# A change to a kernel

A Trainium2 kernel in Tile. Each change is traced through the code before it is run; then its result is given, and at the end why.

## The inputs

From the reference program:

~~~python
D_MODEL = 2048
BATCH = 1
SEQ = 256
DEPTH = 1
A_HEADS = 16
A_KV_HEADS = 4
A_HEAD_DIM = 64
A_GROUP = A_HEADS // A_KV_HEADS
WINDOW = 128
A_BLOCK = 128
A_Q_WIDTH = A_HEADS * A_HEAD_DIM
A_KV_WIDTH = A_KV_HEADS * A_HEAD_DIM
N_BUCKETS = 32
MAX_DISTANCE = 128
B_HEADS = 4
B_KEY_DIM = 128
B_VAL_DIM = 256
B_QK_WIDTH = B_HEADS * B_KEY_DIM
B_V_WIDTH = B_HEADS * B_VAL_DIM
B_GATE_RANK = 16
B_GATE_TAU = 16.0
B_CHUNK = 64
D_FF = -(-(8 * D_MODEL) // (3 * 256)) * 256
EPS = 1e-6
NEG_INF = -1e30
IN_SPLITS = (A_Q_WIDTH, A_KV_WIDTH, A_KV_WIDTH,
             B_QK_WIDTH, B_QK_WIDTH, B_V_WIDTH, B_GATE_RANK, B_V_WIDTH,
             D_MODEL, D_MODEL)
IN_WIDTH = sum(IN_SPLITS)
CHUNK = 64
Q_BLOCK = 128
ROPE_THETA = 500000.0
N_MEM = 256
MLA_HEADS = 8
MLA_NOPE = 128
MLA_ROPE = 64
MLA_V = 128
MLA_Q_LORA = 512
MLA_KV_LORA = 256
DSA_HEADS = 8
DSA_HEAD_DIM = 128
DSA_ROT = DSA_HEAD_DIM // 4
IDX_HEADS = 16
IDX_DIM = 64
IDX_ROT = IDX_DIM // 4
TOPK_MAX = 256
X_HEADS = 4
def setup_inputs(seed=0):
    out = dict(first_inputs(seed))
    for name, value in second_inputs(seed + 1).items():
        if name != "x":
            out[name + "_2"] = value
    return out
def setup_inputs(seed=0):
    import zlib
    import numpy as np
    out = dict(_drawn_inputs(seed))
    spreads = {}
    factors = {'sinks': 4.952,
     'gla_norm_g': 3.458,
     'g_cq_2': 8.0,
     'g_ckv_2': 8.0,
     'g_cross_2': 8.0,
     'g_mem_2': 8.0,
     'g_mlp_2': 9.563,
     'g_final_2': 7.934}
    for name, (base, spread) in spreads.items():
        noise = np.random.default_rng([zlib.crc32(name.encode()), seed]).standard_normal(out[name].shape)
        drawn = base * np.exp(spread * noise) if base else spread * noise
        out[name] = __import__('jax').numpy.asarray(drawn.astype(out[name].dtype))
    for name, factor in factors.items():
        out[name] = (out[name] * factor).astype(out[name].dtype)
    return out
~~~

## The kernel

This version passes the check below. Parts that the changes do not touch are left out, as marked.

~~~python
from contextlib import ExitStack
import concourse.bass as bass
import concourse.tile as tile
from concourse import mybir
from concourse._compat import with_exitstack
F32 = mybir.dt.float32
F32R = mybir.dt.float32r
I32 = mybir.dt.int32
AF = mybir.ActivationFunctionType
ALU = mybir.AluOpType
AX = mybir.AxisListType
P = 128
S = 256
D = 2048
# ... lines 15 to 25 stand in the diff
PI_LIM = 3.1415925
EVEN_FIRST = (0, 2, 1, 3)
class Act:
    def __init__(self, h, l):
        self.pages = [t for _, _, t in h + l]
        self.h, self.l = h, l
    @staticmethod
    def part(parts, k, n):
        for k0, m, t in parts:
            if k0 <= k and k + n <= k0 + m:
                return t[:, k - k0 : k - k0 + n]
        raise IndexError(k)
    def hi(self, k, n=1):
# ... lines 39 to 47 stand in the diff
    tc: tile.TileContext,
    x, norm_mix_g, w_in, sinks, rel_bias, w_gate_up, b_gate, gla_norm_g, w_proj_a, w_proj_b,
    w_out, norm_ffn_g, w_ffn_gate, w_ffn_up, w_ffn_down, norm_final_g, mem_2, positions_2,
    g_mix_2, w_in_2, g_cq_2, g_ckv_2, w_qb_2, w_kvb_2, w_out_2, g_cross_2, g_mem_2, w_q_cross_2,
    w_k_cross_2, w_v_cross_2, w_o_cross_2, g_mlp_2, w_up_2, w_down_2, g_final_2,
    consts, consts_b, out,
):
    nc = tc.nc
    PS = bass.MemoryType.PSUM
    cst = ctx.enter_context(tc.tile_pool(name="cst", bufs=1))
    pages = ctx.enter_context(tc.tile_pool(name="pages", bufs=1))
    bits = ctx.enter_context(tc.tile_pool(name="bits", bufs=1))
    halves = ctx.enter_context(tc.tile_pool(name="halves", bufs=1))
# ... lines 61 to 68 stand in the diff
    free_h = [f"Q{i}" for i in range(NHALF)]
    free_b = [f"B{i}" for i in range(NBIT)]
    low = [NPAGE, NHALF, NBIT]
# ... lines 72 to 78 stand in the diff
        low[:] = [min(a, len(b)) for a, b in zip(low, (free_p, free_h, free_b))]
# ... lines 80 to 96 stand in the diff
            while k < kt:
                n = min(8, kt - k)
                if n <= 4 or not free_p:
                    n = min(n, 4)
                    got.append((k, n, half(f"{nm}{k}", [P, n, S], F32R)))
                else:
                    got.append((k, n, page(f"{nm}{k}", [P, n, S], F32R)))
                k += n
            return got
# ... lines 106 to 113 stand in the diff
    def later(lag, fn):
        pending.append([lag, fn])
    pending = []
    def dense(W, c0, cn, kts, act, jobs, k_off=0, ka=0, src=None, pool=None, first=True, last=True, hold=None, groups=None, evac=None):
        hold = {} if hold is None else hold
        k0 = 0
        for kn in groups or [KG] * (kts // KG):
            if src is None:
                r0 = (k_off + k0) * P
# ... lines 123 to 131 stand in the diff
                for i in range(kn):
                    k = k0 + i
                    end = last and k == kts - 1
                    def three(dst, bk, tok, cols, tr):
                        xh, xl = a.hi(ka + k)[:, 0], a.lo(ka + k)[:, 0]
                        if tok is not None:
                            xh, xl = xh[:, tok], xl[:, tok]
                        wh, wl = hi[:, i, cols], lo[:, i, cols]
                        for j, (u, v) in enumerate(((xh, wh), (xh, wl), (xl, wh)) if not tr else ((xh, wh), (xl, wh), (xh, wl))):
                            st = bk not in seen
                            seen.add(bk)
                            nc.tensor.matmul(
                                dst, lhsT=v if tr else u, rhs=u if tr else v,
                                start=st, stop=end and j == 2, skip_group_check=True,
                            )
                    for kind, off, n, b in jobs:
                        if kind == "N":
                            for t in range(2):
                                if b is None:
# ... lines 151 to 153 left out
                                three(dst, bk, slice(t * P, (t + 1) * P), slice(off, off + n), False)
                        else:
                            for f in range(n // P):
                                g = f if b is None else 2 * b + f
                                dst = acc[:, g // 2, (g % 2) * S : (g % 2 + 1) * S]
                                three(dst, g // 2, None, slice(off + f * P, off + (f + 1) * P), True)
            prog.append(("U", Unit(s, kn, cn, mm, pool is not None and (k0 // KG) % 2 == pool)))
            k0 += kn
# ... lines 162 to 167 stand in the diff
    def sched(u, *steps):
        for gap, fn in steps:
            u += gap
            after.setdefault(int(u), []).append(fn)
        return u
# ... lines 173 to 188 stand in the diff
                else:
                    h = wspl.tile([P, KG, 512], F32R, tag="whi", name="whi")
                    l = wspl.tile([P, KG, 512], F32R, tag="wlo", name="wlo")
                hv = h[:, : u.kn, : u.cn]
# ... lines 193 to 211 stand in the diff
            i += 1
            for p in list(pending):
                p[0] -= 1
                if p[0] <= 0:
                    pending.remove(p)
                    p[1]()
        assert not after and not pending
    def hilo(src, hi, lo, scale=None):
        if scale is None:
            nc.scalar.activation(out=hi, in_=src, func=AF.Copy)
            nc.vector.tensor_sub(out=lo, in0=src, in1=hi.bitcast(F32))
        else:
            nc.scalar.activation(out=hi, in_=src, func=AF.Copy, scale=scale)
            nc.vector.scalar_tensor_tensor(out=lo, in0=src, scalar=scale, in1=hi.bitcast(F32), op0=ALU.mult, op1=ALU.subtract)
    def to_act(src, dst, k, gain=None):
        if gain is None:
            pt = bank("pt", [P, 2, S])
            for a in range(2):
                for t in range(2):
                    nc.tensor.transpose(pt[:, a, t * P : (t + 1) * P], src(t, k + a), ident)
            hilo(pt, dst.hi(k, 2), dst.lo(k, 2))
            return
        for a in range(2):
            pt = bank("pt", [P, S])
# ... lines 236 to 241 stand in the diff
            for t in range(2):
                nc.tensor.transpose(pt[:, a, t * P : (t + 1) * P], src(t, a), ident)
        nc.scalar.activation(out=dst, in_=pt, func=AF.Copy)
    def square_sum(src, acc, n=512):
        j = junk.tile([P, 512], F32, tag="junk", name="junk")
        nc.scalar.activation(out=j[:, :n], in_=src, func=AF.Square, accum_out=acc)
    def rstd(ss, n, dst):
        shape = list(ss.shape)
        v = small("var", shape)
        nc.vector.tensor_scalar(out=v, in0=ss, scalar1=1.0 / n, scalar2=EPS, op0=ALU.mult, op1=ALU.add)
        nc.gpsimd.tensor_tensor(out=dst, in0=v, in1=mhalf[:, : shape[1]], op=ALU.pow)
    def bcast_a(r, scale=1.0):
        dg = bit("dg", [P, 2, P])
        for t in range(2):
            nc.vector.tensor_scalar(out=dg[:, t], in0=ident, scalar1=r[:, t : t + 1], scalar2=scale, op0=ALU.mult, op1=ALU.mult)
        diags.append(dg)
    def bcast_b(dst):
        dg = diags.pop(0)
        pb = bank("pb", [P, S])
        nc.tensor.matmul(pb, lhsT=ones, rhs=dg.rearrange("p t f -> p (t f)"), start=True, stop=True)
        nc.vector.tensor_copy(dst, pb)
        free(dg)
    diags = []
    def scaled(acc, r, dst, n=512):
        nc.scalar.activation(out=dst[:, 0], in_=acc[:, 0, :n], func=AF.Copy, scale=r[:, 0:1])
# ... lines 267 to 273 stand in the diff
    lmat, umat = con[:, 2 * P : 3 * P], con[:, 3 * P : 4 * P]
    ind = con[:, 4 * P : 4 * P + 2]
    invf = con[:, 4 * P + 2 : 4 * P + 58]
    gr = cst.tile([16, P], F32, name="gr")
    gains = cst.tile([P, 102], F32, name="gains")
# ... lines 279 to 282 left out
    st = cst.tile([P, 64], F32, name="st")
    G_MIX, G_FFN, G_MIX2, G_CROSS, G_MEM, G_MLP, G_CQ, G_CKV = 0, 16, 32, 48, 64, 80, 96, 100
    glist = [(norm_mix_g, 16), (norm_ffn_g, 16), (g_mix_2, 16), (g_cross_2, 16), (g_mem_2, 16), (g_mlp_2, 16), (g_cq_2, 4), (g_ckv_2, 2)]
    env = {}
    w1, w2 = w_in[0], w_in_2[0]
    def start(load, split):
        xs = [half(f"x{c}", [P, 2, 512]) for c in range(4)]
# ... lines 290 to 336 left out
        def fn():
            if c == 0:
                env["ssx"] = small("ssx", [P, 2, 4])
            for t in range(2):
                square_sum(env["xs"][c][:, t], env["ssx"][:, t, c : c + 1])
            free(env["xs"][c])
# ... lines 343 to 349 left out
    def attn(nh, nk, score, pv_lhs, out_hi, out_lo, add=None, sink=None, mask=False, parity=False, per=None, order=(0, 1, 2, 3)):
        h = {}
        per = per or 512 // nk
        def a1():
            s = half("p", [P, nh, nk])
            nm = small("nm", [P, nh])
            den = small("den", [P, nh])
            bks = []
            for j0 in range(0, nh, per):
                ps = bank("sc", [P, per, nk])
# ... lines 360 to 363 left out
                if add is not None:
                    nc.vector.tensor_tensor(out=s[:, j0 : j0 + per], in0=ps, in1=add(j0, per), op=ALU.add)
                    src = s[:, j0 : j0 + per]
                else:
                    src = ps
# ... lines 369 to 383 left out
        def a2():
            s = h["p"]
            pT = half("pT", [P, nk // P, nh, P])
            for c in range(nk // P):
                pt = bank("ptr", [P, nh, P])
# ... lines 389 to 428 left out
        def fn(acc):
            if j == 0:
                env["qaT"] = page("qaT", [P, 8, S])
            for b in range(2):
                nc.vector.scalar_tensor_tensor(
                    out=env["qaT"][:, j * 4 + 2 * b : j * 4 + 2 * b + 2], in0=acc[:, b].rearrange("p (f s) -> p f s", f=2),
                    scalar=0.125, in1=env["Rb"][:, None, :].to_broadcast([P, 2, S]), op0=ALU.mult, op1=ALU.mult)
            if j == 1:
                free(env["Rb"])
# ... lines 438 to 461 left out
    def win_attn(g, b):
# ... lines 463 to 469 left out
        def add(j0, n):
            h = (4 * g + j0 // 2) % 8
            return env["bt"][g // 2][:, h : h + 3 : 2, :nk]
        def pv_lhs(c, j):
            return env["varev"][:, 1 - c if b else 0, g * 64 : (g + 1) * 64]
        tok = slice(b * P, (b + 1) * P)
        return attn(
            4, nk, score, pv_lhs, lambda: env["yaT"].hi(2 * g, 2)[:, :, tok], lambda: env["yaT"].lo(2 * g, 2)[:, :, tok],
            add=add, sink=(sinkb[:, 0, 4 * g : 4 * g + 4], sinkb[:, 1, 4 * g : 4 * g + 4]), parity=True, per=2)
# ... lines 479 to 481 left out
        def fn(acc):
            if name not in env:
                env[name] = get()
            scaled(acc, env["r"], env[name][:, :, off : off + n], n)
        return fn
    def evac_vb(j):
        def fn(acc):
            if j == 0:
                env["vb"] = page("vb", [P, 2, 1024])
            o, n = [(0, 348), (348, 346), (694, 330)][j]
            scaled(acc, env["r"], env["vb"][:, :, o : o + n], n)
            if j == 2:
                gl = small("gl", [P, 2, 16])
                for t in range(2):
                    nc.vector.tensor_scalar_mul(out=gl[:, t], in0=acc[:, t, 330:346], scalar1=env["r"][:, t : t + 1])
                env["gl"] = gl
# ... lines 498 to 554 left out
        def fn():
            if h0 == 0:
                env["qdT"] = half("qdT", [P, 4, S])
                env["kdT"] = half("kdT", [P, 4, S])
            to_T(lambda t, a: env["qb"][:, t, (h0 + a) * P : (h0 + a + 1) * P], env["qdT"][:, h0 : h0 + 2])
            to_T(lambda t, a: env["kdec"][:, t, (h0 + a) * P : (h0 + a + 1) * P], env["kdT"][:, h0 : h0 + 2])
            if h0 == 2:
                free(env["qb"], env["kdec"])
        return fn
    def gla_att():
        at = half("attT", [P, 2, 4, P])
        nc.vector.memset(at, 0.0)
        for t in range(2):
            pa = bank("pa", [P, 4, P])
            tok = slice(t * P, (t + 1) * P)
# ... lines 570 to 574 left out
    def gla_state(h):
        def fn():
# ... lines 577 to 582 left out
            for n in range(3):
                r0 = (n % 2) * 64
# ... lines 585 to 592 left out
    def gla_out(h):
        def fn():
# ... lines 595 to 599 left out
            for t in range(2):
                nc.tensor.matmul(po[:, t], lhsT=env["attT"][:, t, h], rhs=vb[:, t, hv], start=True, stop=False, skip_group_check=True)
                for n in (2 * t, 2 * t + 1):
                    if n:
                        r0 = (n % 2) * 64
# ... lines 605 to 614 left out
    def gla_silu(t):
        def fn():
# ... lines 617 to 619 left out
            for c in range(2):
                cs = slice(c * 512, (c + 1) * 512)
                sg = half("sgo", [P, 512])
# ... lines 623 to 636 left out
        def fn():
            if k == 0:
                env["ybT"] = new_act("ybT", 8)
            to_act(lambda t, kk: env["vb"][:, t, kk * P : (kk + 1) * P], env["ybT"], k)
            if k == 6:
                free(env["vb"])
        return fn
    def evac_ga(j):
        def fn(acc):
            if j == 0:
                env["mg"] = [page("mg0", [P, D]), page("mg1", [P, D])]
            for t in range(2):
                nc.scalar.activation(out=env["mg"][t][:, j * 512 : (j + 1) * 512], in_=acc[:, t], func=AF.Sigmoid, scale=env["r"][:, t : t + 1])
        return fn
    def evac_pa(j):
        def fn(acc):
            for t in range(2):
                m = env["mg"][t][:, j * 512 : (j + 1) * 512]
                nc.vector.tensor_tensor(out=m, in0=m, in1=acc[:, t], op=ALU.mult)
        return fn
    def evac_gb(j):
        def fn(acc):
            env["sgb"] = half("sgb", [P, 2, 512])
            for t in range(2):
                nc.scalar.activation(out=env["sgb"][:, t], in_=acc[:, t], func=AF.Sigmoid, scale=env["r"][:, t : t + 1])
        return fn
    def evac_pb(j):
        def fn(acc):
# ... lines 665 to 667 left out
            for t in range(2):
                m = mg[t][:, j * 512 : (j + 1) * 512]
                nc.vector.tensor_tensor(out=sgb[:, t], in0=sgb[:, t], in1=acc[:, t], op=ALU.mult)
                nc.vector.tensor_tensor(out=m, in0=m, in1=sgb[:, t], op=ALU.add)
# ... lines 672 to 674 left out
            def tr(k, lastk):
                def g():
                    to_act(lambda t, kk: mg[t][:, kk * P : (kk + 1) * P], env["mT"], k)
                    if lastk:
                        free(*mg)
                return g
# ... lines 681 to 692 stand in the diff
                for t in range(2):
                    make(j, t, acc, h[t][:, j * 512 : (j + 1) * 512])
                for t in range(2):
# ... lines 696 to 702 stand in the diff
        s2 = small("s2", [P, 2])
        nc.vector.reduce_sum(out=s2, in_=env[ssname], axis=AX.X)
        rstd(s2, D, st[:, col : col + 2])
        return st[:, col : col + 2]
    def load_x(j):
        def fn():
            xr = half("xr", [P, 2, 512])
            nc.gpsimd.dma_start(xr, x[0, :, j * 512 : (j + 1) * 512].rearrange("(t p) f -> p t f", p=P))
            env[f"xr{j}"] = xr
        return fn
    def make_h1(j, t, acc, dst):
        xr = env[f"xr{j}"]
# ... lines 715 to 746 stand in the diff
            for t in range(2):
                d = env["h"][t][:, j * 512 : (j + 1) * 512]
                nc.vector.tensor_tensor(out=d, in0=d, in1=acc[:, t], op=ALU.add)
            if j == 3:
                free(env["ffT"])
        return fn
    def make_h2(j, t, acc, dst):
        nc.vector.tensor_tensor(out=dst, in0=dst, in1=acc[:, t], op=ALU.add)
# ... lines 755 to 757 left out
        nc.vector.tensor_tensor(out=dst, in0=dst, in1=env["gf"][:, j * 512 : (j + 1) * 512], op=ALU.mult)
        if j == 3 and t == 1:
            free(env["gf"], env["ffT"])
    res_h2 = residual("u2T", G_MIX2, "ssx2", make_h2)
    def load_gf():
        env["gf"] = page("gf", [P, D])
# ... lines 764 to 782 left out
    def rope_table(i):
        def fn():
            ang = env["ang"]
            kk = small("kk", [P, 2, 56])
# ... lines 787 to 812 left out
        def fn(acc):
            if j == 0:
                r_two()
                env["ck"] = page("ck", [P, 2, 832])
            scaled(acc, env["r"], env["ck"][:, :, j * 416 : (j + 1) * 416], 416)
# ... lines 818 to 835 left out
        def fn():
            ck = env["ck"]
            if i == 0:
                env["cqT"] = new_act("cqT", 4)
                env["ckvT"] = new_act("ckvT", 2)
            if i < 2:
                to_act(lambda t, kk: ck[:, t, kk * P : (kk + 1) * P], env["cqT"], 2 * i, G_CQ)
            else:
                to_act(lambda t, kk: ck[:, t, 512 + kk * P : 512 + (kk + 1) * P], env["ckvT"], 0, G_CKV)
# ... lines 845 to 852 left out
    def krope_b():
        kr2 = env["kr2"]
        env["krT"] = bit("krT", [P, S])
        pt = bank("ptk", [P, S])
# ... lines 857 to 861 left out
        def fn(acc):
            if j == 0:
                env[name] = page(name, [P, 8, S])
            for b in range(2):
                nc.vector.tensor_tensor(
                    out=env[name][:, j * 4 + 2 * b : j * 4 + 2 * b + 2], in0=acc[:, b].rearrange("p (f s) -> p f s", f=2),
                    in1=env[Rn][:, None, :].to_broadcast([P, 2, S]), op=ALU.mult)
# ... lines 869 to 876 left out
        def fn():
            to_T(lambda t, a: env["qr"][:, t, (2 * i + a) * P : (2 * i + a + 1) * P], env["qrT"][:, 2 * i : 2 * i + 2])
            if i == 1:
                free(env["qr"])
        return fn
    def evac_mv(j):
        def fn(acc):
            if j == 0:
                env["mv"] = page("mv", [P, 2, 1024])
            scaled(acc, st[:, 30:32], env["mv"][:, :, j * 512 : (j + 1) * 512])
            if j == 1:
                free(env["cqT"], env["ckvT"], env["Rq"], env["Rkv"])
        return fn
    def mla_attn(g, qt):
        nk = P * (qt + 1)
        tok = slice(qt * P, (qt + 1) * P)
# ... lines 893 to 909 left out
        def fn(acc):
            if j == 0:
                env["qi"] = page("qi", [P, 2, 1024])
                env["kiw"] = half("kiw", [P, 2, 144])
            if j < 2:
                scaled(acc, env["r"], env["qi"][:, :, j * 368 : (j + 1) * 368], 368)
            else:
                scaled(acc, env["r"], env["qi"][:, :, 736:1024], 288)
                for t in range(2):
                    nc.vector.tensor_scalar_mul(out=env["kiw"][:, t, 64:144], in0=acc[:, t, 288:368], scalar1=env["r"][:, t : t + 1])
# ... lines 920 to 928 left out
    def idx_k():
        kiw = env["kiw"]
        env["kiT"] = bit("kiT", [P, S])
        pt = bank("pti", [P, S])
# ... lines 933 to 937 left out
        def fn():
            if i == 0:
                env["qiT"] = page("qiT", [P, 8, S])
            to_T(lambda t, a: env["qi"][:, t, (2 * i + a) * P : (2 * i + a + 1) * P], env["qiT"][:, 2 * i : 2 * i + 2])
            if i == 3:
                free(env["qi"])
        return fn
    def idx_score(qt, h0):
        nk = P * (qt + 1)
        per = 512 // nk
        def fn():
            if h0 == 0:
                env["isc"] = bit("isc", [P, S])
            tok = slice(qt * P, (qt + 1) * P)
            for par in range(2):
                ps = bank("psi", [P, per, nk])
# ... lines 954 to 989 left out
        def fn(acc):
            env[f"vd{j}"] = half("vd", [P, 2, 512])
            scaled(acc, env["r"], env[f"vd{j}"])
        return fn
    def evac_qk(name, j, sc):
        def fn(acc):
# ... lines 996 to 1003 left out
            def tr(i):
                def g():
                    to_T(lambda t, a: t_[:, t, (2 * i + a) * P : (2 * i + a + 1) * P], env[f"{name}{j}"][:, 2 * i : 2 * i + 2])
                    if i == 1:
                        free(t_)
                return g
# ... lines 1010 to 1013 left out
    def dsa_attn(g, qt):
        nk = P * (qt + 1)
        tok = slice(qt * P, (qt + 1) * P)
        def score(j, dst):
            nc.tensor.matmul(dst, lhsT=env[f"qd{g}"][:, j, tok], rhs=env[f"kd{g}"][:, j, :nk], start=True, stop=True)
        def add(j0, n):
            return env["sel"][:, qt, :nk][:, None, :].to_broadcast([P, n, nk])
# ... lines 1021 to 1032 left out
        def fn():
            if c == 0:
                env["ssm"] = cst.tile([P, 2, 4], F32, name="ssm")
                env["memT"] = new_act("memT", 16)
            m = half("mem", [P, 2, 512])
            nc.gpsimd.dma_start(m, mem_2[0, :, c * 512 : (c + 1) * 512].rearrange("(t p) f -> p t f", p=P))
            env[f"mem{c}"] = m
# ... lines 1040 to 1053 left out
        def fn(acc):
            env[name] = half(name, [P, 4, S])
            for b in range(2):
                nc.vector.tensor_tensor(
                    out=env[name][:, 2 * b : 2 * b + 2], in0=acc[:, b].rearrange("p (f s) -> p f s", f=2),
                    in1=env[Rn][:, None, :].to_broadcast([P, 2, S]), op=ALU.mult)
# ... lines 1060 to 1064 left out
        def fn():
            env[name] = bit(name, [P, S])
            bcast_b(env[name])
        return fn
    def evac_vx(i):
        def fn(acc):
            if i == 0:
                env["vx"] = half("vx", [P, 2, 512])
                env["xoT"] = new_act("xoT", 4)
            scaled(acc, st[:, 40:42], env["vx"][:, :, i * 256 : (i + 1) * 256], 256)
            if i == 1:
                free(env["memT"])
        return fn
    def cross_attn(qt):
        tok = slice(qt * P, (qt + 1) * P)
# ... lines 1080 to 1083 left out
    def cross_pv(h0, get):
        def fn():
# ... lines 1086 to 1092 left out
            hilo(po, env["xoT"].hi(h0, 2), env["xoT"].lo(h0, 2))
# ... lines 1094 to 1096 left out
    def make_x4(j, t, acc, dst):
        nc.vector.tensor_tensor(out=dst, in0=dst, in1=acc[:, t], op=ALU.add)
    res_x4 = residual("x4T", G_MLP, "ssx4", make_x4)
    def evac_wide(j, first):
        def fn(acc):
            if first:
                env["r"] = rnorm("ssx4", 48)
            if j == 0:
                env["ffT"] = new_act("ffT", 16)
            u = half("u", [P, 2, 512])
# ... lines 1107 to 1113 stand in the diff
        env["gfin"] = page("gfin", [P, D])
        row_bc(env["gfin"], g_final_2.rearrange("(o d) -> o d", o=1))
    def last_sums(j, t, acc):
        if "ssx5" not in env:
            env["ssx5"] = small("ssx5", [P, 2, 4])
        cs = slice(j * 512, (j + 1) * 512)
        d = env["h"][t][:, cs]
        nc.vector.tensor_tensor(out=d, in0=d, in1=acc[:, t], op=ALU.add)
        square_sum(d, env["ssx5"][:, t, j : j + 1])
    def evac_last(j):
        def fn(acc):
            for t in range(2):
                last_sums(j, t, acc)
            if j < 2:
                last_gain(j)
        return fn
    def last_gain(j):
        cs = slice(j * 512, (j + 1) * 512)
        for t in range(2):
            d = env["h"][t][:, cs]
            nc.gpsimd.tensor_tensor(out=d, in0=d, in1=env["gfin"][:, cs], op=ALU.mult)
    def last_chunk():
        W, c0, hold, kept = w_down_2[0], 1536, {}, []
        def mm_half(t, k0, hi, lo):
            acc, a, tok = hold[t], env["ffT"], slice(t * P, (t + 1) * P)
            for i in range(KG):
                xh, xl = a.hi(k0 + i)[:, 0, tok], a.lo(k0 + i)[:, 0, tok]
                for j, (u, v) in enumerate(((xh, hi[:, i]), (xh, lo[:, i]), (xl, hi[:, i]))):
                    nc.tensor.matmul(acc[:, t], lhsT=u, rhs=v, start=k0 + i == 0 and j == 0, stop=k0 + i == 15 and j == 2)
        for k0 in range(0, 16, KG):
# ... lines 1144 to 1154 stand in the diff
            for t in range(2):
                last_sums(3, t, hold[t])
                if t == 0:
                    for k0, hi, lo in kept:
                        mm_half(1, k0, hi, lo)
# ... lines 1160 to 1162 left out
                r = st[:, 52 + t : 53 + t]
                rstd(s2, D, r)
                nc.vector.tensor_tensor(out=h[:, c0:], in0=h[:, c0:], in1=env["gfin"][:, c0:], op=ALU.mult)
                for c in range(4):
                    d = h[:, c * 512 : (c + 1) * 512]
                    if c % 2:
                        nc.scalar.activation(out=d, in_=d, func=AF.Copy, scale=r)
# ... lines 1170 to 1172 left out
        F(finish)
    full = [("N", 0, 512, None)]
    fullT = [("T", 0, 512, None)]
    A = lambda n: (lambda: env[n])
    def attention(u, gap, items, d2=4, d3=2):
# ... lines 1178 to 1196 left out
    for j, (o, n) in enumerate([(2560, 348), (2908, 346), (3254, 346)]):
        dense(w1, o, n, 16, A("uT"), [("N", 0, n, None)], evac=evac_vb(j))
    u = sched(
        U(), (1, gla_gate), (2, gla_log), (4, gla_decay), (1, gla_exp(0)), (2, gla_exp(1)), (3, gla_tr(0)), (1, gla_tr(2)), (3, gla_att))
    for j in range(2):
        dense(w1, 3600 + 512 * j, 512, 16, A("uT"), full, evac=evac_to("og", lambda: page("og", [P, 2, 1024]), 512, 512 * j))
    for h in range(4):
        u = sched(u, (2, gla_state(h)), (3, gla_out(h)))
    u = sched(max(u, U()), (2, gla_silu(0)), (2, gla_silu(1)), (3, gla_yT(0)), (1, gla_yT(2)), (1, gla_yT(4)), (1, gla_yT(6)))
    for j in range(4):
        dense(w1, 4624 + 512 * j, 512, 16, A("uT"), full, evac=evac_ga(j))
        dense(w_proj_a[0], 512 * j, 512, 8, A("yaT"), full, evac=evac_pa(j))
    assert u < U()
    F(lambda: free(env["yaT"]))
    for j in range(4):
        dense(w1, 6672 + 512 * j, 512, 16, A("uT"), full, evac=evac_gb(j))
        dense(w_proj_b[0], 512 * j, 512, 8, A("ybT"), full, evac=evac_pb(j))
    for j in range(4):
        sched(U() - 3, (0, load_x(j)))
# ... lines 1216 to 1229 stand in the diff
    for j in range(2):
        dense(w2, 416 * j, 416, 16, A("u2T"), [("N", 0, 416, None)], evac=evac_ck(j))
    sched(U(), (1, ck_stats), (3, ck_R), (1, ck_tr(0)), (1, ck_tr(1)), (1, ck_tr(2)), (1, krope_a), (4, krope_b))
    for j in range(3):
        dense(w2, 3904 + 368 * j, 368, 16, A("u2T"), [("N", 0, 368, None)], evac=evac_qi(j))
    qbv = w_qb_2[0].rearrange("(k p) (h c) -> k p h c", p=P, c=192)
    kvv = w_kvb_2[0].rearrange("(k p) (h c) -> k p h c", p=P, c=256)
    sched(U(), (2, q_rope), (4, q_rope_tr(0)), (1, q_rope_tr(1)))
    sched(U(), (0, idx_rope), (4, idx_k), (1, idx_tr(0)), (1, idx_tr(1)), (1, idx_tr(2)), (1, idx_tr(3)))
    dense(None, 0, 512, 4, A("cqT"), full, src=heads(qbv, 0, 8, 128, 192), evac=evac_qr)
    for j in range(2):
        dense(None, 0, 512, 4, A("cqT"), fullT, src=heads(qbv, 4 * j, 4, 0, 128), evac=evac_T("qnT", j, "Rq"))
    for j in range(2):
        dense(None, 0, 512, 2, A("ckvT"), fullT, src=heads(kvv, 4 * j, 4, 0, 128), evac=evac_T("knT", j, "Rkv"))
    for j in range(2):
        dense(None, 0, 512, 2, A("ckvT"), full, src=heads(kvv, 4 * j, 4, 128, 256), evac=evac_mv(j))
    u = attention(U() + 1, 2.5, [mla_attn(g, qt) for g in range(2) for qt in range(2)])
# ... lines 1247 to 1279 left out
    c0, c1 = cross_attn(0), cross_attn(1)
# ... lines 1281 to 1307 left out
_OUTS = [((1, 256, 2048), "float32")]
# ... lines 1309 to 1331 left out
def kernel(**inputs):
# ... lines 1333 to 1341 left out
    for name, a in given.items():
        arrays[f"in_{name}_dram"] = a
        args.append(nc.dram_tensor(f"in_{name}_dram", a.shape, _mybir.dt.from_np(a.dtype), kind="ExternalInput").ap())
    for i, (shape, dtype) in enumerate(_OUTS):
        dt = _mybir.dt.from_np(_np.dtype(dtype))
        args.append(nc.dram_tensor(f"out_{i}_dram", shape, dt, kind="ExternalOutput").ap())
# ... lines 1348 to 1350 left out
    got = tuple(r.results[0][f"out_{i}_dram"] for i in range(len(_OUTS)))
    return got[0]
~~~

## The check

Each version is built for the chip and then run in the instruction-level simulator with its race detector on. The run must end, and the outputs must be finite and agree with the reference within bounds. A version can fail by a data race, a semaphore race, a deadlock, NaN or inf, wrong values, a read of memory that it has not written, or a refusal by the build. The simulator fills memory that was never written with NaN and refuses most reads of bytes that still belong to an earlier tile. Tile gives a tile its slot at its first write; tiles of one tag take their slots in the order in which the code first writes them, while other ready work may be reordered; a deadlock over slots is found when the kernel is built.

## Change 1, to the kernel above

~~~diff
--- before.py
+++ after.py
@@ -15,11 +15,11 @@
 EPS = 1e-6
 NEG = -1e30
 KG = 2
-LEAD = 3
+LEAD = 4
 RAWB = 6
 NPAGE = 12
-NHALF = 8
-NBIT = 8
+NHALF = 6
+NBIT = 5
 TWO_PI = 6.283185307179586
 TWO_PI_PARTS = (6.0, 0.28125, 253 / 2**17, TWO_PI - 6.28125 - 253 / 2**17)
 MAGIC = 12582912.0
@@ -39,9 +39,34 @@
         return self.part(self.h, k, n)
     def lo(self, k, n=1):
         return self.part(self.l, k, n)
+class Sums:
+    def __init__(self, kinds, new):
+        self.kinds, self.pages, self.at, last = kinds, [], [], None
+        for i, kind in enumerate(kinds):
+            if kind == "S":
+                t = new(f"sum{i}")
+                self.pages.append(t)
+                self.at.append((t, 0, 4))
+            elif last is None:
+                last = new(f"sum{i}")
+                self.pages.append(last)
+                self.at.append((last, 0, 2))
+            else:
+                self.at.append((last, 4, 2))
+                last = None
+    def parts(self, p):
+        t, o, n = self.at[p]
+        return t[:, o : o + n], t[:, o + n : o + 2 * n]
+class Acc:
+    def __init__(self, tiles):
+        self.tiles = tiles
+    def __getitem__(self, key):
+        return self.tiles[key[1]][(key[0], *(key[2:] or (slice(None),)))]
+class Quad:
+    pass
 class Unit:
-    def __init__(self, src, kn, cn, mm, pool=False, keep=False):
-        self.src, self.kn, self.cn, self.mm, self.pool, self.keep = src, kn, cn, mm, pool, keep
+    def __init__(self, src, kn, cn, mm, pool=False, keep=False, quad=None, part=None):
+        self.src, self.kn, self.cn, self.mm, self.pool, self.keep, self.quad, self.part = src, kn, cn, mm, pool, keep, quad, part
 @with_exitstack
 def kernel_body(
     ctx: ExitStack,
@@ -61,8 +86,8 @@
     wraw = ctx.enter_context(tc.tile_pool(name="wraw", bufs=RAWB))
     wspl = ctx.enter_context(tc.tile_pool(name="wspl", bufs=LEAD + 1))
     sm = ctx.enter_context(tc.tile_pool(name="sm", bufs=4))
-    psa = ctx.enter_context(tc.tile_pool(name="psa", bufs=2, space=PS))
-    pss = ctx.enter_context(tc.tile_pool(name="pss", bufs=4, space=PS))
+    wsum = ctx.enter_context(tc.tile_pool(name="wsum", bufs=2))
+    psum = ctx.enter_context(tc.tile_pool(name="psum", bufs=1, space=PS))
     dram = ctx.enter_context(tc.tile_pool(name="dram", bufs=1, space=bass.MemoryType.DRAM))
     ctx.enter_context(tc.manual_schedule())
     free_p = [f"P{i}" for i in range(NPAGE)]
@@ -72,7 +97,7 @@
     owner = {}
     def take(lst, pool, name, shape, dt):
         if not lst:
-            raise RuntimeError(f"no room for {name}: {sorted((v[1], v[3]) for v in owner.values())}")
+            raise RuntimeError(f"no room for {name}: {sorted((str(v[1]), v[3]) for v in owner.values())}")
         tag = lst.pop(0)
         t = pool.tile(shape, dt, tag=tag, name=name)
         owner[id(t)] = (lst, tag, t, name)
@@ -80,17 +105,43 @@
         return t
     def page(name, shape, dt=F32):
         return take(free_p, pages, name, shape, dt)
+    split_pages = []
     def half(name, shape, dt=F32):
-        return take(free_h, halves, name, shape, dt) if free_h else page(name, shape, dt)
+        if free_h:
+            return take(free_h, halves, name, shape, dt)
+        for sp in split_pages:
+            if sp["free"]:
+                break
+        else:
+            sp = {"page": page(name, [P, 2, 1024]), "free": [0, 1]}
+            split_pages.append(sp)
+        i, n = sp["free"].pop(0), 1
+        for m in shape[1:]:
+            n *= m
+        v = sp["page"][:, i, :n]
+        if dt is not F32:
+            v = v.bitcast(dt)
+        if len(shape) > 2:
+            names = "abcde"[: len(shape) - 1]
+            v = v.rearrange(f"p ({' '.join(names)}) -> p {' '.join(names)}", **dict(zip(names, shape[1:])))
+        v = v[: shape[0]]
+        owner[id(v)] = (sp, i, v, name)
+        return v
     def bit(name, shape, dt=F32):
         return take(free_b, bits, name, shape, dt)
     def free(*ts):
         for t in ts:
-            if isinstance(t, Act):
+            if isinstance(t, (Act, Sums)):
                 free(*t.pages)
             else:
                 lst, tag = owner.pop(id(t))[:2]
-                lst.append(tag)
+                if isinstance(lst, dict):
+                    lst["free"].append(tag)
+                    if len(lst["free"]) == 2:
+                        split_pages.remove(lst)
+                        free(lst["page"])
+                else:
+                    lst.append(tag)
     def new_act(name, kt):
         def parts(nm):
             got, k = [], 0
@@ -106,8 +157,20 @@
         return Act(parts(name + "h"), parts(name + "l"))
     def small(name, shape, dt=F32):
         return sm.tile(shape, dt, tag="s" + str(shape[1:]), name=name)
+    rot, pair = [4, 5, 6, 7], [0]
     def bank(name, shape):
-        return pss.tile(shape, F32, tag="ps", name=name)
+        rot.append(rot.pop(0))
+        return psum.tile(shape, F32, tag=f"b{rot[-1]}", name=name)
+    def new_acc():
+        if len(rot) == 1:
+            rot[:], pair[0] = [4, 5, 6, 7], 0
+        b = 2 * pair[0]
+        pair[0] = 1 - pair[0]
+        return Acc([psum.tile([P, 512], F32, tag=f"b{b + i}", name="acc") for i in range(2)])
+    def new_seven():
+        rot[:] = [7]
+        at = {1: 0, 3: 1, 5: 4, 7: 5, 6: 6, 4: 2, 2: 3}
+        return {i: psum.tile([P, 512], F32, tag=f"b{b}", name="acc") for i, b in at.items()}
     prog = []
     def F(fn):
         prog.append(("F", fn))
@@ -123,9 +186,10 @@
                 s = [(lambda r, kn=kn: r[:, :kn, :cn], W[r0 : r0 + kn * P, c0 : c0 + cn].rearrange("(k p) f -> p k f", p=P))]
             else:
                 s = src(k0, kn)
+            s = [s]
             def mm(hi, lo, k0=k0, kn=kn):
                 if k0 == 0 and first:
-                    hold["acc"] = psa.tile([P, 2, 512], F32, tag="acc", name="acc")
+                    hold["acc"] = new_acc()
                     hold["seen"] = set()
                 acc, seen = hold["acc"], hold["seen"]
                 a = act()
@@ -162,6 +226,79 @@
         if last and evac is not None:
             F(lambda: evac(hold["acc"]))
         return hold
+    def dense2(Wa, ca, Wb, cb, kts, act, sums, kinds, evac):
+        n, hold, last_s = kts // 2, {}, max(i for i, k in enumerate(kinds) if k == "S")
+        assert kinds[0] == "S" and kinds[n - 1] == "C"
+        def blk(W, c, k, m=1):
+            return W[k * P : (k + m) * P, c : c + 512].rearrange("(k p) f -> p k f", p=P)
+        def three(i, a, w, stop=False):
+            g = hold["g"][i]
+            st = i not in hold["seen"]
+            hold["seen"].add(i)
+            for j, (u, v) in enumerate(((a[0], w[0]), (a[0], w[1]), (a[1], w[0]))):
+                nc.tensor.matmul(g, lhsT=u, rhs=v, start=st and j == 0, stop=stop and j == 2, skip_group_check=True)
+        def begin():
+            hold["g"], hold["seen"] = new_seven(), set()
+        for p in range(n):
+            k = 2 * p
+            def q(t, i, k=k):
+                tok, a = slice(t * P, (t + 1) * P), act()
+                return a.hi(k + i)[:, 0, tok], a.lo(k + i)[:, 0, tok]
+            def sm_(i, p=p):
+                h, l = sums().parts(p)
+                return h[:, i], l[:, i]
+            if kinds[p] == "S":
+                qd = Quad()
+                fin = p == last_s
+                def mx(hi, lo, p=p, q=q, sm_=sm_, fin=fin):
+                    if p == 0:
+                        begin()
+                    three(1, q(0, 0), (hi[:, 0], lo[:, 0]), fin)
+                    three(3, sm_(3), (hi[:, 1], lo[:, 1]))
+                def mu(hi, lo, sm_=sm_, fin=fin):
+                    three(5, sm_(0), (hi[:, 0], lo[:, 0]))
+                    three(7, sm_(2), (hi[:, 1], lo[:, 1]), fin)
+                def mv(hi, lo, q=q, sm_=sm_, fin=fin):
+                    three(6, sm_(1), (hi[:, 0], lo[:, 0]), fin)
+                    three(4, q(1, 1), (hi[:, 1], lo[:, 1]))
+                    if fin:
+                        hold["c"] = early(hold["g"])
+                def my(hi, lo, q=q):
+                    three(2, q(0, 1), (hi[:, 0], lo[:, 0]))
+                x = [(lambda r: r[:, 0:1], blk(Wb, cb, k)), (lambda r: r[:, 1:2], blk(Wa, ca, k + 1))]
+                y = [(lambda r: r[:, 0:1], blk(Wa, ca, k)), (lambda r: r[:, 1:2], blk(Wb, cb, k + 1))]
+                for src, kn, mm, part in (([x, y], 2, mx, "x"), ([], 2, mu, "u"), ([], 2, mv, "v"), ([], 1, my, "y")):
+                    prog.append(("U", Unit(src, kn, 512, mm, quad=qd, part=part)))
+            else:
+                end = p == n - 1
+                def ma(hi, lo, q=q, sm_=sm_, end=end):
+                    for i in range(2):
+                        three(5, q(1, i), (hi[:, i], lo[:, i]), end and i == 1)
+                    for i in range(2):
+                        three(3, sm_(i), (hi[:, i], lo[:, i]), end and i == 1)
+                def mb(hi, lo, q=q, end=end):
+                    for i in range(2):
+                        three(2, q(0, i), (hi[:, i], lo[:, i]), end and i == 1)
+                    for i in range(2):
+                        three(4, q(1, i), (hi[:, i], lo[:, i]), end and i == 1)
+                for W, c, mm in ((Wa, ca, ma), (Wb, cb, mb)):
+                    prog.append(("U", Unit([[(lambda r: r, blk(W, c, k, 2))]], 2, 512, mm)))
+        def early(g):
+            c = [half("c0", [P, 2, 512]), half("c1", [P, 2, 512])]
+            nc.scalar.activation(out=c[0][:, 1], in_=g[1], func=AF.Copy)
+            nc.vector.tensor_tensor(out=c[0][:, 0], in0=c[0][:, 1], in1=g[6], op=ALU.add)
+            nc.vector.tensor_tensor(out=c[1][:, 1], in0=c[0][:, 0], in1=g[7], op=ALU.add)
+            return c
+        def finish():
+            g, c = hold["g"], hold["c"]
+            add = lambda out, a, i: nc.vector.tensor_tensor(out=out, in0=a, in1=g[i], op=ALU.add)
+            add(c[0][:, 0], c[0][:, 0], 5)
+            add(c[0][:, 0], c[0][:, 0], 3)
+            add(c[1][:, 0], c[1][:, 1], 5)
+            add(c[0][:, 1], c[0][:, 1], 2)
+            add(c[1][:, 1], c[1][:, 1], 4)
+            evac(c)
+        F(finish)
     after = {}
     def U():
         return sum(kind == "U" for kind, _ in prog)
@@ -173,16 +310,39 @@
     def emit(start):
         us = [e for kind, e in prog if kind == "U"]
         raws, spl = {}, {}
+        ahead = {"next": 0, "raw": 0}
         def load(i):
-            if i < len(us):
+            if i != ahead["next"]:
+                return
+            ahead["next"] += 1
+            raws[i] = []
+            for pieces in us[i].src:
                 r = wraw.tile([P, KG, 512], F32, tag="raw", name="raw")
-                for dst, ap in us[i].src:
+                for dst, ap in pieces:
                     nc.sync.dma_start(dst(r), ap)
-                raws[i] = r
+                raws[i].append(r)
+                ahead["raw"] += 1
+        def load_more():
+            while ahead["next"] < len(us) and ahead["raw"] + len(us[ahead["next"]].src) <= RAWB:
+                load(ahead["next"])
         def split(i):
             if i < len(us):
-                u = us[i]
-                r = raws.pop(i)[:, : u.kn, : u.cn]
+                u, q = us[i], us[i].quad
+                got = raws.pop(i)
+                gone = 1
+                if q is None:
+                    r = got[0]
+                elif u.part == "x":
+                    q.x, q.y = got
+                    q.u = wsum.tile([P, 2, 512], F32, tag="sum", name="wu")
+                    q.v = wsum.tile([P, 2, 512], F32, tag="sum", name="wv")
+                    nc.vector.tensor_tensor(out=q.u, in0=q.x, in1=q.y[:, 0:1].to_broadcast([P, 2, 512]), op=ALU.subtract)
+                    r = q.x
+                elif u.part == "y":
+                    r = q.y[:, 1:2]
+                else:
+                    r, gone = (q.u if u.part == "u" else q.v), 0
+                r = r[:, : u.kn, : u.cn]
                 if u.keep:
                     hl = page("kept", [P, 2, KG, 512], F32R)
                     h, l = hl[:, 0], hl[:, 1]
@@ -193,19 +353,23 @@
                 nc.scalar.activation(out=hv, in_=r, func=AF.Copy)
                 eng = nc.gpsimd if u.pool else nc.vector
                 eng.tensor_tensor(out=l[:, : u.kn, : u.cn], in0=r, in1=hv.bitcast(F32), op=ALU.subtract)
+                if u.part == "x":
+                    nc.vector.tensor_tensor(out=q.v[:, 0], in0=q.x[:, 1], in1=q.u[:, 0], op=ALU.add)
+                    nc.vector.tensor_tensor(out=q.v[:, 1], in0=q.y[:, 1], in1=q.v[:, 0], op=ALU.subtract)
                 spl[i] = (h, l)
+                ahead["raw"] -= gone
         start(load, split)
         for j in range(LEAD):
             if j > 1:
                 split(j)
-            load(j + RAWB)
+            load_more()
         i = 0
         for kind, e in prog:
             if kind == "F":
                 e()
                 continue
             split(i + LEAD)
-            load(i + LEAD + RAWB)
+            load_more()
             e.mm(*spl.pop(i))
             for fn in after.pop(i, ()):
                 fn()
@@ -236,6 +400,29 @@
             for t in range(2):
                 nc.tensor.transpose(pt[:, t * P : (t + 1) * P], src(t, k + a), ident)
             hilo(pt, dst.hi(k + a)[:, 0], dst.lo(k + a)[:, 0], gains[:, gain + k + a : gain + k + a + 1])
+    def to_act_sums(src, dst, sums, k, gain):
+        f = half("f", [P, 4, S])
+        pt = bank("pt", [P, 2, S])
+        for a in range(2):
+            for t in range(2):
+                nc.tensor.transpose(pt[:, a, t * P : (t + 1) * P], src(t, k + a), ident)
+        for a in range(2):
+            nc.scalar.activation(out=f[:, a], in_=pt[:, a], func=AF.Copy, scale=gains[:, gain + k + a : gain + k + a + 1])
+        hilo(f[:, 0:2], dst.hi(k, 2), dst.lo(k, 2))
+        a1, a2 = f[:, 0:2, :P], f[:, 0:2, P:]
+        h, l = sums.parts(k // 2)
+        if sums.kinds[k // 2] == "S":
+            v = f[:, 2:4].rearrange("p a (b s) -> p (a b) s", b=2)
+            stt = nc.vector.scalar_tensor_tensor
+            stt(out=v[:, 0], in0=a2[:, 0], scalar=-1.0, in1=a2[:, 1], op0=ALU.mult, op1=ALU.subtract)
+            nc.vector.tensor_sub(out=v[:, 2], in0=a1[:, 0], in1=a2[:, 0])
+            stt(out=v[:, 1], in0=v[:, 0], scalar=-1.0, in1=a1[:, 0], op0=ALU.mult, op1=ALU.subtract)
+            nc.vector.tensor_sub(out=v[:, 3], in0=a1[:, 1], in1=v[:, 1])
+        else:
+            v = f[:, 2].rearrange("p (b s) -> p b s", b=2)
+            nc.vector.tensor_sub(out=v, in0=a1, in1=a2)
+        hilo(v, h, l)
+        free(f)
     def to_T(src, dst):
         pt = bank("ptT", [P, 2, S])
         for a in range(2):
@@ -267,7 +454,7 @@
         nc.vector.tensor_scalar_mul(out=dst[:, 1], in0=acc[:, 1, :n], scalar1=r[:, 1:2])
     def row_bc(dst, src):
         nc.gpsimd.dma_start(dst, src.to_broadcast(list(dst.shape)))
-    junk = ctx.enter_context(tc.tile_pool(name="junk", bufs=2))
+    junk = ctx.enter_context(tc.tile_pool(name="junk", bufs=1))
     NCON = consts.shape[1]
     con = cst.tile([P, NCON], F32, name="con")
     ident, jrev = con[:, 0:P], con[:, P : 2 * P]
@@ -681,12 +868,14 @@
             for a in range(2):
                 later(2 + a, tr(4 * j + 2 * a, j == 3 and a == 1))
         return fn
-    def residual(name_T, gain, ssname, make):
+    def residual(name_T, gain, ssname, make, kinds=None):
         def evac(j):
             def fn(acc):
                 if j == 0:
                     env[ssname] = small(ssname, [P, 2, 4])
                     env[name_T] = new_act(name_T, 16)
+                    if kinds is not None:
+                        env[name_T + "s"] = Sums(kinds, lambda nm: half(nm, [P, 8, P], F32R))
                 if "h" not in env:
                     env["h"] = [page("h0", [P, D]), page("h1", [P, D])]
                 h = env["h"]
@@ -696,7 +885,11 @@
                     square_sum(h[t][:, j * 512 : (j + 1) * 512], env[ssname][:, t, j : j + 1])
                 for a in range(2):
                     k = 4 * j + 2 * a
-                    later(2 + a, lambda k=k: to_act(lambda t, kk: h[t][:, kk * P : (kk + 1) * P], env[name_T], k, gain))
+                    src = lambda t, kk: h[t][:, kk * P : (kk + 1) * P]
+                    if kinds is None:
+                        later(2 + a, lambda k=k: to_act(src, env[name_T], k, gain))
+                    else:
+                        later(2 + a, lambda k=k: to_act_sums(src, env[name_T], env[name_T + "s"], k, gain))
             return fn
         return evac
     def rnorm(ssname, col):
@@ -715,32 +908,28 @@
         nc.vector.tensor_tensor(out=dst, in0=xr[:, t], in1=acc[:, t], op=ALU.add)
         if t == 1:
             free(xr)
-    res_h1 = residual("zT", G_FFN, "ssh1", make_h1)
-    def evac_gate(j):
-        def fn(acc):
-            if j == 0:
-                env["r"] = rnorm("ssh1", 16)
-            env["sg"] = half("sg", [P, 2, 512])
-            for t in range(2):
-                nc.scalar.activation(out=env["sg"][:, t], in_=acc[:, t], func=AF.Silu, scale=env["r"][:, t : t + 1])
-        return fn
-    def ff_tr(gu, j, lag):
+    kinds_z = "SCCSCSCC"
+    res_h1 = residual("zT", G_FFN, "ssh1", make_h1, kinds_z)
+    def ff_tr(gu, j, lag, gap, gone):
         def tr(a):
             def g():
-                to_act(lambda t, kk: gu[:, t, (kk - 4 * j) * P : (kk - 4 * j + 1) * P], env["ffT"], 4 * j + 2 * a)
+                to_act(lambda t, kk: gu(t)[:, (kk - 4 * j) * P : (kk - 4 * j + 1) * P], env["ffT"], 4 * j + 2 * a)
                 if a == 1:
-                    free(gu)
+                    free(*gone)
             return g
         for a in range(2):
-            later(lag + a, tr(a))
-    def evac_up(j, n):
-        def fn(acc):
+            later(lag + gap * a, tr(a))
+    def evac_gu(j, n, first):
+        def fn(c):
+            if first:
+                env["r"] = rnorm("ssh1", 16)
             if j == 0:
                 env["ffT"] = new_act("ffT", 4 * n)
-            sg = env["sg"]
-            for t in range(2):
-                nc.vector.scalar_tensor_tensor(out=sg[:, t], in0=acc[:, t], scalar=env["r"][:, t : t + 1], in1=sg[:, t], op0=ALU.mult, op1=ALU.mult)
-            ff_tr(sg, j, 1)
+            for t in range(2):
+                nc.scalar.activation(out=c[t][:, 0], in_=c[t][:, 0], func=AF.Silu, scale=env["r"][:, t : t + 1])
+            for t in range(2):
+                nc.vector.scalar_tensor_tensor(out=c[t][:, 0], in0=c[t][:, 1], scalar=env["r"][:, t : t + 1], in1=c[t][:, 0], op0=ALU.mult, op1=ALU.mult)
+            ff_tr(lambda t: c[t][:, 0], j, 4 if j < n - 1 else 3, 2 if j < n - 1 else 1, c)
         return fn
     def evac_down(j):
         def fn(acc):
@@ -1107,7 +1296,7 @@
             for t in range(2):
                 nc.scalar.activation(out=u[:, t], in_=acc[:, t], func=AF.Relu, scale=env["r"][:, t : t + 1])
             nc.vector.tensor_tensor(out=u, in0=u, in1=u, op=ALU.mult)
-            ff_tr(u, j, 2)
+            ff_tr(lambda t: u[:, t], j, 2, 1, [u])
         return fn
     def load_gfin():
         free(env["x4T"])
@@ -1144,11 +1333,11 @@
             def mm(hi, lo, k0=k0):
                 if k0 == 0:
                     for t in range(2):
-                        hold[t] = psa.tile([P, 2, 512], F32, tag="acc", name="acc")
+                        hold[t] = new_acc()
                 kept.append((k0, hi, lo))
                 mm_half(0, k0, hi, lo)
             r0 = (48 + k0) * P
-            src = [(lambda r: r, W[r0 : r0 + KG * P, c0 : c0 + 512].rearrange("(k p) f -> p k f", p=P))]
+            src = [[(lambda r: r, W[r0 : r0 + KG * P, c0 : c0 + 512].rearrange("(k p) f -> p k f", p=P))]]
             prog.append(("U", Unit(src, KG, 512, mm, pool=(k0 // KG) % 2 == 1, keep=k0 < 16 - (LEAD + 1) * KG)))
         def finish():
             last_gain(2)
@@ -1216,14 +1405,14 @@
         dense(w_out[0], 512 * j, 512, 16, A("mT"), full, evac=res_h1(j))
     F(lambda: free(env["mT"]))
     parts = [(0, 4), (4, 4), (8, 3)]
+    zsums = A("zTs")
     for i, (c0, n) in enumerate(parts):
         for j in range(n):
             o = (c0 + j) * 512
-            dense(w_ffn_gate[0], o, 512, 16, A("zT"), full, evac=evac_gate(j if i == 0 else 9))
-            dense(w_ffn_up[0], o, 512, 16, A("zT"), full, evac=evac_up(j, n))
+            dense2(w_ffn_gate[0], o, w_ffn_up[0], o, 16, A("zT"), zsums, kinds_z, evac_gu(j, n, i == 0 and j == 0))
         if i == 2:
             sched(U() - 10, (0, load_gf))
-            F(lambda: free(env["zT"]))
+            F(lambda: free(env["zT"], env["zTs"]))
         for j in range(4):
             dense(w_ffn_down[0], 512 * j, 512, 4 * n, A("ffT"), full, k_off=4 * c0, evac=res_h2(j) if i == 2 else evac_down(j))
     sched(U() - 80, (0, rope_angles), (10, rope_table(0)), (10, rope_table(1)))
~~~

### Trace

1. Hunks in order.
- Constants: `LEAD` 3→4, `NHALF` 8→6, `NBIT` 8→5.
- Classes `Sums`, `Acc`, `Quad`; `Unit` gains `quad`, `part`.
- Pools: `psa`/`pss` become one `psum` pool, bufs=1, tags b0..b7; new `wsum`, tag "sum", bufs 2.
- `half` may cut a page in two; `free` handles such halves.
- `bank`, `new_acc`, `new_seven` choose bank tags.
- `dense` wraps its source in a list; `dense2` computes gate and up together with seven accumulators.
- `emit`: loading by count of raw tiles; `split` forms weight sums.
- `to_act_sums` forms activation sums; junk bufs 2→1.
- `residual` takes `kinds`; `evac_gu` replaces gate and up; `ff_tr` has new arguments; `last_chunk` and the FFN loop follow.

2. Is the algebra right for an "S" pair? Write A11, A12 for token block 0 at k, k+1, and A21, A22 for block 1; B11, B21 for `Wa`, B12, B22 for `Wb`. x=[B12,B21], y=[B11,B22]. `q.u` = [B12−B11, B21−B11]. `q.v[:, 0]` = x[1]+u[0] = B21+B12−B11; `q.v[:, 1]` = B22−v0. In `to_act_sums`, v0 = −A21−A22, v2 = A11−A21, v1 = A21+A22−A11, v3 = A12−v1. Products: g1=A11·B12, g3=v3·B21, g5=v0·u0, g7=v2·u1, g6=v1·v0w, g4=A22·v1w, g2=A12·B22.
 - g1+g6+g5 = A11B11−A11B21+A21B21+A22B21. Adding g3 leaves A11B11+A12B21: gate, block 0. Adding g7 instead leaves A21B11+A22B21: gate, block 1.
 - g1+g2 is up for block 0. g1+g6+g7 = A21B12+A22B21+A22B12−A22B11, and g4 completes it to A21B12+A22B22.
 `finish` adds exactly these, and `add(c[1][:, 0], c[1][:, 1], 5)` runs before `c[1][:, 1]` receives g4.

3. Is a "C" pair consistent? `ma` puts A2·Wa into g5, which goes to both gate outputs, and (A1−A2)·Wa into g3, which goes only to block 0; the result is A1·Wa and A2·Wa. `mb` puts A1·Wb in g2 and A2·Wb in g4. `Sums.parts` returns 4+4 slots for S and 2+2 for C, matching `sm_` indices 0..3 and 0..1.

4. Accumulation flags. `kinds_z` = "SCCSCSCC": n=8, last S at 5, pair 7 is C, so the assertion holds. Each of the seven accumulators owns a bank: {1:0,3:1,5:4,7:5,6:6,4:2,2:3}. `start=st and j == 0` is set once per bank. The Trainium skill's PSUM page says a first matmul clears the whole bank's bits on its quadrants; no second group shares a bank here. g1, g7, g6 stop at pair 5, before `early` reads them; g5, g3, g2, g4 stop at pair 7, before `finish`. Each `tensor_tensor` has one PSUM input.

5. Can a bank be reissued while its tile still has unissued readers? Within `dense2` `rot[:] = [7]`, so transposes use b7 alone, apart from the seven. F(finish) precedes the next `mx` at p=0 in `prog`. The following down `dense` calls `new_acc`, which resets `rot` and uses b0,b1 after `finish` was written. Ordinary dense alternates pairs (0,1),(2,3) as two buffers did. A dense held open over two others would differ from a free pool; the calls with `first`/`last` are in omitted lines, and no printed call does this. `last_chunk`: hold[0] uses tile 0 of one pair, hold[1] tile 1 of the other; the unused tiles are never written and so take no slot.

6. Does `Acc` index as used? `acc[:, t]` gives `tiles[t][:, :]`; `acc[:, 0, :n]` and `acc[:, g // 2, a:b]` give a column slice; `acc[:, b].rearrange("p (f s) ...")` works on [P,512]. Printed uses all have an integer second index.

7. Raw tiles. Quad x loads two raws, u and v none, y none; `gone` is 1, 0, 0, 1. After split x, count still includes y, whose last read is split y. x's tile is read by u, its own split and v, all written inside the x split before `ahead["raw"] -= gone`. So at most six raws have unissued readers, equal to the six slots. Could `raws.pop(i)` miss? When unit i comes to split, only y can be outstanding; 1+2≤6, so it was loaded. The `start` body is omitted; the guard `i != ahead["next"]` makes repeated loads harmless.

8. wspl holds `LEAD + 1` = 5; at step i, units i..i+4 are live: five. `wsum` holds u and v; the first writes come in the order wu, wv; the next x split follows splits u and v (S at 0, 3, 5). `last_chunk`: keep for k0<16−10=6 gives three kept pages; k0=6..14 are five units in five slots, retained to `finish`, with no later split.

9. Timing of transposes. After w_out j=3, sums for k=12 and 14 are made after 2 and 3 units; pair 6 begins at unit 4+2+2+4+2+4=18. ff_tr of a middle j runs 4 and 6 units into the next `dense2`, before its `early` at pair 5 (starting at unit 14). For the last j, lags 3 and 4; with n=3, down units index 4 and 5 need k=8 and 10, written after units 2 and 3. With n=4 the needed units are 6 and 7. All written first.

10. Space in pages and halves. At res_h1's first evac: mT 4, zT 4, h 2 pages, two xr halves; six sum halves take four halves and one split page: 11 of 12. `f` takes the half freed by xr0. In the FFN: zT 4, h 2, split 1, ffT 4 = 11; c0,c1 use the two free halves, freed before the next `early`. Part 3: 4+2+1, ffT 2 pages and two quarter parts in a split page (c holds the halves), = 10, gf makes 11. Rope allocations and the other phases' halves and bits are in omitted lines.

11. Split half: `sp["page"][:, i, :n]`, bitcast, rearranged, kept in `owner` so its id stays unique; `Act.pages` and `Sums.pages` hold the same object, so `free` finds it. Both halves must return before the page does. Reused bytes lie in the same tile, where Tile orders overlapping accesses.

12. Bytes: halves −8 KiB, bits −3 KiB (1 KiB each as printed), junk −2, wspl +8, wsum +8: +3 KiB per partition. The printed large pools sum to 96+24+5+2+24+40+8=199 KiB against about 208 usable in the Trainium skill's SBUF page. The omitted constants prevent a full total; the printed ones are a few KiB. PSUM: eight tags of 2 KiB fill eight banks exactly.

13. Operands: `q.y[:, 0:1].to_broadcast` and all sums start at partition 0, so the quadrant hang in the Trainium skill's VectorE page does not arise. F32R outputs feed all matmuls. `rnorm("ssh1", 16)` is called at the first evac, after all four h chunks.

14. Forecast: no fault follows from printed lines. The riskiest new access is the reuse of b4..b6 by `new_seven` and then by `bank`, closed by F(finish) standing before the next units. Remaining doubt lies in space for omitted allocations and bank tiles held across four others. A pass is expected.

Verdict before the run: it passes the check (chance of passing: 82 in 100).

### Result

The version passed the check. It also gave the right result on a Trainium2 chip.

## Why change 1 passed

A near version read memory that it had not written, or went out of bounds:

~~~text
RuntimeError: Attempt to read data for sbuf tensor ffTh8_9614 (id: 1641) accessed memory that's potentially conflicting with
  - ffTh0_7561 (line 102, id: 1262)
~~~

From that version to this one:

~~~diff
--- before.py
+++ after.py
@@ -911,5 +911,5 @@
     kinds_z = "SCCSCSCC"
     res_h1 = residual("zT", G_FFN, "ssh1", make_h1, kinds_z)
-    def ff_tr(gu, j, lag, gone):
+    def ff_tr(gu, j, lag, gap, gone):
         def tr(a):
             def g():
@@ -919,5 +919,5 @@
             return g
         for a in range(2):
-            later(lag + 2 * a, tr(a))
+            later(lag + gap * a, tr(a))
     def evac_gu(j, n, first):
         def fn(c):
@@ -930,5 +930,5 @@
             for t in range(2):
                 nc.vector.scalar_tensor_tensor(out=c[t][:, 0], in0=c[t][:, 1], scalar=env["r"][:, t : t + 1], in1=c[t][:, 0], op0=ALU.mult, op1=ALU.mult)
-            ff_tr(lambda t: c[t][:, 0], j, 4, c)
+            ff_tr(lambda t: c[t][:, 0], j, 4 if j < n - 1 else 3, 2 if j < n - 1 else 1, c)
         return fn
     def evac_down(j):
@@ -1297,5 +1297,5 @@
                 nc.scalar.activation(out=u[:, t], in_=acc[:, t], func=AF.Relu, scale=env["r"][:, t : t + 1])
             nc.vector.tensor_tensor(out=u, in0=u, in1=u, op=ALU.mult)
-            ff_tr(lambda t: u[:, t], j, 2, [u])
+            ff_tr(lambda t: u[:, t], j, 2, 1, [u])
         return fn
     def load_gfin():
~~~

The easiest place to break is the last gate/up chunk of the third part, n = 3. Its transposes wait in `pending`, while the first down `dense` already reads `ffT`. That dense has 12 k-tiles, so six units; unit 5 (from 0) reads k = 10 and 11.

In the near version `later(lag + 2 * a, tr(a))` with lag 4 ran the writers after four and six units. The k = 8 pair arrived before unit 4, but k = 10 only after unit 5 had been written. Its message fits: `ffTh8_9614` holds k = 8 to 11 and sits on bytes of the older `ffTh0_7561`, so the unwritten half still belonged to that tile. The message names the two tiles; that the read was k = 10 in unit 5 is likely, from the count.

Here `4 if j < n - 1 else 3, 2 if j < n - 1 else 1` gives lags 3 and 4, so the writes precede units 3 and 4, ahead of units 4 and 5. With n = 4 the need comes at units 6 and 7, so even lags 4 and 6 sufficed.

The deciding rule: Tile takes its dependencies in the order in which the code writes the accesses, so a read written before its writer does not wait for it, and the simulator refuses the earlier tile's bytes that it finds.

The trace in hindsight. Step 9 decided it: "written after units 2 and 3" for needs at units 4 and 5 recounts correctly, and it is the very count the near version missed. Step 10's "two quarter parts in a split page" also fits the message's tile.

Step 13 is false in "F32R outputs feed all matmuls": `bcast_b` multiplies by `dg`, from `bit("dg", [P, 2, P])`, whose default is `F32`. The new matmuls do take `F32R`.

Step 14 ranks the bank reuse as riskiest; the near version's run shows the `ff_tr` lag was closer to failing.

Steps 5, 10 and 12 left doubts to omitted lines: held accumulators, other phases' pages, constants' bytes. The pass settles these for the build and simulator, and the chip gave the right result.

To carry over. When a change delays the writers of an operand by a count of work units, recount for the shortest following consumer, here the part with n = 3, that each delayed write is issued before the unit that reads it.
